# A change to a kernel

A Trainium2 kernel in raw Bass. Each change is traced through the code before it is run; then its result is given, and at the end why.

## The inputs

From the reference program:

~~~python
D_MODEL = 1024
BATCH = 1
SEQ = 256
DEPTH = 1
GRID_W = 64
CTX_LEN = 256
N_HEADS = 4
D_KEY = D_MODEL // 2
D_VAL = D_MODEL
HEAD_K = D_KEY // N_HEADS
HEAD_V = D_VAL // N_HEADS
DECAY_RANK = 16
DECAY_TAU = 16.0
CHUNK = 64
D_CONV = D_MODEL
CONV_W = 3
D_FF = ((-(-8 * D_MODEL // 3)) + 255) // 256 * 256
EPS = 1e-6
IN_SPLITS = (D_KEY, D_KEY, D_VAL, D_VAL, 2 * DECAY_RANK, D_CONV, D_CONV, D_CONV, D_MODEL, D_MODEL)
N_IN = sum(IN_SPLITS)
Q_BLOCK = 128
D_FF_2 = 2816
FFN_RES_WEIGHT = 0.5
ADA_SUBLAYERS = 3
ADA_WIDTH = ADA_SUBLAYERS * 3 * D_MODEL
MLA_HEADS = 8
MLA_Q_RANK = 256
MLA_KV_RANK = 128
MLA_NOPE = 64
MLA_ROPE = 32
MLA_V = 64
ROPE_THETA = 10000.0
CA_HEADS = 8
CA_HEAD_DIM = 64
CA_LEFT_CHUNKS = 8
CA_BAND = CA_LEFT_CHUNKS + 1
MAX_REL_DIST = 256
CA_WIDTH = CA_HEADS * CA_HEAD_DIM
MLA_OUT_WIDTH = MLA_HEADS * MLA_V
W_IN_COLS = MLA_Q_RANK + MLA_KV_RANK + MLA_ROPE + 3 * CA_WIDTH + 2 * D_MODEL
NEG_INF = -1e30
_drawn_inputs = setup_inputs
def setup_inputs(seed=0):
    out = dict(first_inputs(seed))
    for name, value in second_inputs(seed + 1).items():
        if name != "x":
            out[name + "_2"] = value
    return out
def setup_inputs(seed=0):
    import zlib
    import numpy as np
    out = dict(_drawn_inputs(seed))
    spreads = {}
    factors = {'ctx': 2.909,
     'c_ctx': 4.092,
     'b_ada': 4.261,
     'g_mix': 6.292,
     'w_dec_up': 3.168,
     'b_dec': 38.377,
     'g_head': 64.0,
     'g_ffn': 29.118,
     'g_final': 2.794,
     'mla_q_norm_2': 8.0,
     'mla_kv_norm_2': 3.252,
     'rel_bias_2': 4.617,
     'ffn2_norm_2': 3.999}
    for name, (base, spread) in spreads.items():
        noise = np.random.default_rng([zlib.crc32(name.encode()), seed]).standard_normal(out[name].shape)
        drawn = base * np.exp(spread * noise) if base else spread * noise
        out[name] = __import__('jax').numpy.asarray(drawn.astype(out[name].dtype))
    for name, factor in factors.items():
        out[name] = (out[name] * factor).astype(out[name].dtype)
    return out
~~~

## The kernel

This version passes the check below. Parts that the changes do not touch are left out, as marked.

~~~python
import math
from contextlib import ExitStack
import concourse.bass as bass
from concourse import mybir
F32 = mybir.dt.float32
F32R = mybir.dt.float32r
U32 = mybir.dt.uint32
I32 = mybir.dt.int32
ALU = mybir.AluOpType
ACT = mybir.ActivationFunctionType
AX = mybir.AxisListType
P = 128
D = 1024
T = 256
# ... lines 15 to 34 left out
P1 = ([("dd", 0)] + [("k", n) for n in range(2)] + [("v", n) for n in range(4)] + [("q", n) for n in range(2)]
      + [(s, n) for n in range(4) for s in ("cb", "cc", "ch")] + [("g", n) for n in range(4)]
      + [("conv_out", n) for n in range(4)] + [(s, n) for s in ("ga", "gb") for n in range(4)]
# ... lines 38 to 46 left out
U_K, U_V, U_Q, U_CB = (P1.index((s, 0)) for s in ("k", "v", "q", "cb"))
TOKEN_MAJOR = ("v", "g", "mix_out", "ql", "kl", "cv", "out2")
def unit_banks(base, plan):
    banks, held, before = [], {}, []
    for n, (kind, m) in enumerate(plan):
        if n == 0:
            b = [0, 7] if kind == "dd" else [0]
        elif kind in DUAL:
            b = [4, 7] if n % 2 == 0 else [5, 6]
        elif kind in ("uq", "ukv"):
            b = [0, 1, 2, 3]
        elif kind in ("bra", "brb"):
            b = [4, 5] if m % 2 == 0 else [6, 7]
        else:
            b = [4 + n % 2]
        before.append(sorted({held[x] for x in b if x in held}))
        for x in b:
            held[x] = n
        banks.append(b)
    return banks, before
BANKS1, BEFORE1 = unit_banks(0, P1)
BANKS2, BEFORE2 = unit_banks(0, P2)
DVE_EVACS = ("ch", "g", "gla_out", "mix_out", "bra", "brb", "out2")
def evac_counts(plan, start_act, start_dve):
    a, v, out = start_act, start_dve, []
    for kind, _ in plan:
        if kind in DVE_EVACS:
            v += 1
            out.append(("dve", v))
        else:
            a += 1
            out.append(("act", a))
    return out, a, v
EV1, A1, V1 = evac_counts(P1, 0, 0)
EV2, _, _ = evac_counts(P2, A1, V1)
JOBS = []
for _kind in ("mla", "ca"):
    JOBS += [(_kind, 0, (0, 2, 4, 6)), (_kind, 0, (1, 3, 5, 7))]
    JOBS += [(_kind, 1, hs) for hs in ((0, 2), (1, 3), (4, 6), (5, 7))]
NJ = len(JOBS)
ADA = []
for _blk, _col in ((0, 2), (0, 3), (0, 4), (0, 5),
                   (1, 0), (1, 1), (1, 2), (1, 3), (1, 4),
                   (1, 5), (1, 6), (1, 7),
                   (1, 8)):
    ADA += [(_blk, _col * D + 256 * n) for n in range(4)]
NADA1, NADAF, NADA2 = 16, 10, 12
ADA_P2 = NADA1 + 2 * NADAF
ADA_LAST = ADA_P2 + NADA2
ADA_FFN = [n for n in range(len(ADA)) if NADA1 <= n < ADA_P2 or n >= ADA_LAST]
ADA_MIX = [n for n in range(len(ADA)) if n not in ADA_FFN]
ADA_DVE = [n for n in range(len(ADA)) if n in ADA_FFN or ADA_P2 <= n < ADA_P2 + 4]
ADA_POOL = [n for n in range(len(ADA)) if n not in ADA_DVE]
LAST_STEPS = (0, NF - 4, NF - 3, NF - 2)
def ada_pos(n):
    return n if n < NADA1 else n - NADA1 if n < ADA_P2 else n - ADA_P2
GATE_UNITS = [0, 12, 24, 36, 48]
NORM_UNITS = {2: (4, 8), 3: (16, 20), 4: (28, 32), 5: (40, 44)}
VEC = {"g_mix": 0, "g_ffn": 8, "ffn1_norm_2": 16, "mix_norm_2": 24, "ffn2_norm_2": 32,
# ... lines 106 to 111 stand in the diff
    with ExitStack() as ctx:
        def sb(name, shape, dt=F32):
            return ctx.enter_context(nc.sbuf_tensor(name, shape, dt))
        def sem(name):
            return ctx.enter_context(nc.semaphore(name))
        X = sb("X", [P, TT, D])
        raw = [sb(f"raw{i}", [P, KD * UC]) for i in range(RING)]
        whi = [sb(f"whi{i}", [P, KD * UC], F32R) for i in range(RING)]
        wlo = [sb(f"wlo{i}", [P, KD * UC], F32R) for i in range(RING)]
        ada_raw = sb("ada_raw", [P, KD, UC])
        A_both = sb("A_both", [P, KD, 2, T], F32R)
        A_hi, A_lo = A_both[:, :, 0, :], A_both[:, :, 1, :]
        B_hi = sb("B_hi", [P, KD, T], F32R)
        B_lo = sb("B_lo", [P, KD, T], F32R)
        KB = 256
        arena = sb("arena", [P, 87 * KB])
        ones = sb("ones", [P, P])
        twin = [ctx.enter_context(nc.psum_tensor(f"twin{i}", [P, 2, 512], F32)) for i in range(4)]
        bank = [twin[i // 2][:, i % 2, :] for i in range(8)]
        def at(kb, words):
            return arena[:, int(kb * KB):int(kb * KB) + words]
        def at3(kb, *shape):
            n = math.prod(shape)
            v = at(kb, n)
            if len(shape) == 2:
                return v.rearrange("p (a b) -> p a b", a=shape[0])
            if len(shape) == 3:
                return v.rearrange("p (a b c) -> p a b c", a=shape[0], b=shape[1])
            return v
        ident = at(85, P)
        small = int(85.5 * KB)
        used = [0]
        def cols(*shape):
            n = math.prod(shape)
            v = arena[:, small + used[0]:small + used[0] + n]
            used[0] += n
            assert used[0] <= 384
            return v if len(shape) == 1 else v.rearrange("p (a b) -> p a b", a=shape[0])
        vec = cols(80)
        bcol = cols(BROWS)
        c3 = cols(KD, 3)
        shift = cols(2, KD)
        scale = cols(2, KD)
        ss = cols(16)
        rstd = cols(16)
        part8 = cols(8)
        oss = cols(8)
        orstd = cols(8)
        one = cols(1)
        mhalf = cols(4)
        trig = cols(2 * TT * HR)
# ... lines 163 to 247 left out
        dve_evac = sem("dve_evac")
# ... lines 249 to 271 left out
        as_mm = sem("as_mm")
# ... lines 273 to 361 left out
        x_part = sem("x_part")
# ... lines 363 to 375 left out
        def ada_done(n):
            if n in ADA_DVE:
                return ada_mac, KD * (ada_order(n) + 1)
            return ada_sum, ada_order(n) + 1
# ... lines 380 to 396 left out
        def unit_source(kind, n):
            w1, w2 = a["w_in"][0], a["w_in_2"][0]
            first = {"dd": (w1, DD0), "k": (w1, K0), "v": (w1, V0), "q": (w1, Q0), "g": (w1, G0), "cb": (w1, CB0),
                     "cc": (w1, CC0), "ch": (w1, CHH0), "ga": (w1, GA0), "gb": (w1, GB0),
                     "conv_out": (a["w_conv_out"][0], 0), "gla_out": (a["w_gla_out"][0], 0),
# ... lines 402 to 422 left out
        def _(sp):
# ... lines 424 to 429 left out
            def load_ada(n):
                sp.wait_ge(*ada_done(n - 1))
                sp.dma_start(ada_raw[:], ada_source(n)).then_inc(ada_landed, 16)
            def load_ffn(f):
# ... lines 434 to 445 left out
                def step(i, m):
# ... lines 447 to 449 left out
                    if f < 2:
# ... lines 451 to 453 left out
                        if n0 == NADA1 and m == 0:
                            sp.wait_ge(*ada_done(n0 - 1))
# ... lines 456 to 464 left out
                load(u0 + 3 * NF - 1, 0, w_out[:, 2 * (NF - 1):2 * NF, :], 2)
            for s, name in enumerate(("c", "c_ctx", "c_2")):
                src = a[name] if name == "c_ctx" else a[name].rearrange("o n -> (o n)")
                sp.dma_start(craw[:, s, :], src.rearrange("(p k) -> p k", k=KD)).then_inc(c_in, 16)
            for j in range(8):
                if j == 2:
                    for name, r0 in VEC.items():
                        v = a[name]
                        n = math.prod(v.shape) // P
                        src = bass.AP(tensor=v.tensor, offset=0, ap=[[P, n], [1, P]])
                        sp.dma_start(vrows[r0:r0 + n, :], src).then_inc(vec_in, 16)
                    for name, r0, n in (("b_ada", 0, 48), ("b_ada_2", 48, 72)):
                        src = bass.AP(tensor=a[name].tensor, offset=0, ap=[[P, n], [1, P]])
                        sp.dma_start(brows[r0:r0 + n, :], src).then_inc(vec_in, 16)
                sp.dma_start(ada0[j], a["w_ada"][0].rearrange("(p k) n -> p k n", k=KD)[:, :, UC * j:UC * j + UC])\
                    .then_inc(start_ada[j], 16)
                if j == 3:
                    sp.dma_start(ctxX, a["ctx"].rearrange(tok, p=P)).then_inc(x_in[0], 16)
                    sp.dma_start(X[:], a["x"].rearrange(tok, p=P)).then_inc(x_in[1], 16)
            for u, (kind, n) in enumerate(P1):
                load_unit(u, kind, n)
                if (kind, n) == ("gla_out", 0):
                    sp.wait_ge(on_done, 8)
                    sp.dma_start(Xr, a["x"].rearrange(tok, p=P)).then_inc(xr_in, 16)
            load_ffn(0)
            sp.wait_ge(x_ready, 2)
            for q, name in enumerate(("g_final", "final_norm_2")):
                if q == 0:
                    sp.dma_start(finrow[q], a[name].partition_broadcast(P)).then_inc(fin_in, 16)
            rb = a["rel_bias_2"]
            sp.dma_start(U, bass.AP(tensor=rb.tensor, offset=129 * H2, ap=[[H2, P], [1, T * H2]])).then_inc(u_in, 16)
            sp.dma_start(posi.bitcast(I32), a["positions_2"].rearrange("o (t p) -> p (o t)", p=P),
                         allow_slow_non_contiguous=True).then_inc(pos_in, 16)
            load_ffn(1)
            for n2, (kind, n) in enumerate(P2):
                load_unit(BASE_P2 + n2, kind, n)
            load_ffn(2)
            sp.wait_ge(x_ready, 6)
            sp.dma_start(finrow[1], a["final_norm_2"].partition_broadcast(P)).then_inc(fin_in, 16)
            yv = out.rearrange(tok, p=P)
            for t in range(TT):
                sp.wait_ge(out_done, t + 1)
                sp.dma_start(yv[:, t, 0:512], XN[:, t, 0:512]).then_inc(stored, 16)
                sp.wait_ge(out_act, t + 1)
                sp.dma_start(yv[:, t, 512:D], XN[:, t, 512:D]).then_inc(stored, 16)
            sp.wait_ge(stored, 64)
        def hidden_part(v, m):
            return v[:, 2 * (m % 3):2 * (m % 3) + 2, :].rearrange("p a b -> p (a b)")
        def norm_source(n):
            return ctxX if n == 0 else X[:] if n == 1 else XN
        def norm_dest(n):
            return (B_hi, B_lo) if n == 0 else (A_hi, A_lo)
# ... lines 517 to 523 stand in the diff
            return 4 + 4 * (n - 2) + 2 * (k // 4) + k % 2 + 1
        def norm_count(n, k):
            return 8 + 8 * (n - 2) + k + 1
        def low_count(n):
            return 8 * n
        def norm_fp32(n):
            return HF1[n] if n < 2 else HF
        def head_group(n2, half):
            return {6: half, 7: 2 + half, 8: 4 + half, 9: 6 + half}.get(n2)
        def score_bank(j):
            return 3 if j % 2 and j < NJ - 2 else 6
        def job_slot(n2, half):
            return 2 * (n2 - 10) + half if 10 <= n2 < 18 else None
        def gla_pass(g):
            d, p = divmod(g, 2)
            return d, p, [c if d == 0 else NC - 1 - c for c in range(NC)]
        def middle_and_last(d):
            return (CH // 2 - 1, CH - 1) if d == 0 else (CH // 2, 0)
        def state(g, n):
            return Eb[g] if n == 0 else later_S[g % 2][n - 1]
        def kv_order(g, n):
            return 6 * (g // 2) + 2 * n + g % 2 + 1
        def q_order(g):
            return 2 * (g % 2) + g // 2 + 1
        def pair3(v):
            return v.rearrange("p (h t) -> p h t", h=2)
        @block.gpsimd
        def _(pool):
            n_chain = [0]
            def link(ins):
                n_chain[0] += 1
                ins.then_inc(pool_chain, 1)
                pool.wait_ge(pool_chain, n_chain[0])
            def root(dst, src, width):
                link(nc.gpsimd.tensor_scalar(dst, src, 1.0 / width, EPS, ALU.mult, ALU.add))
                return nc.gpsimd.tensor_tensor(dst, dst, mhalf[:, 0:dst.shape[1]], ALU.pow)
            def gate_bias(r):
                blk, c0 = ADA[GATE_UNITS[r]]
                b = a["b_ada"] if blk == 0 else a["b_ada_2"]
                pool.dma_start(GR, b[0, c0:c0 + D].partition_broadcast(P)).then_inc(gr_in, 16)
            def negative_root(dst, src):
                return nc.gpsimd.tensor_tensor(dst, src, mhalf[:, 0:dst.shape[1]], ALU.pow)
            def norm(n):
                for t in range(TT):
                    c = 2 * n + t
                    pool.wait_ge(sq_done, c + 1)
                    root(rstd[:, c:c + 1], ss[:, c:c + 1], D).then_inc(rstd_done, 1)
            def split_norm(n):
                pool.wait_ge(part_done, 1 if n == 2 else 2)
                p0 = PARTIAL[n]
                part = ss[:, p0:p0 + TT]
                link(nc.gpsimd.tensor_scalar(part, part, EPS, None, ALU.add))
# ... lines 576 to 605 left out
            def load_ada(n):
                if n:
                    pool.wait_ge(*ada_done(n - 1))
                else:
                    pool.wait_ge(as_mm, 1)
# ... lines 611 to 627 left out
            nc.gpsimd.memset(ones[:], 1.0)
# ... lines 629 to 681 left out
        def _(act):
# ... lines 683 to 763 left out
            def evac1(u):
                kind, n = P1[u]
                eng, count = EV1[u]
# ... lines 767 to 785 left out
                elif kind == "conv_out":
# ... lines 787 to 848 left out
            def gla_front(u):
                if u == U_K:
# ... lines 851 to 853 left out
                if u == U_K + 1:
# ... lines 855 to 859 left out
                if u == U_V:
                    decays(2)
                    decays(3)
                if u == U_V + 2:
                    for g in range(4):
                        ctx_key_tokens(g)
                if u == U_V + 3:
# ... lines 867 to 1042 left out
                    head_squares()
            partial_squares(2)
            evac1(N1 - 1)
            squares(2)
            modulate(2)
            ffn(0)
            piece_squares(0)
            modulate(3)
            ffn(1)
            piece_squares(1)
            modulate(4)
            second()
            squares(5)
            modulate(5)
            ffn(2)
            piece_squares(2)
            for t in range(TT):
                act.wait_ge(frs_done, 2 + t + 1)
                act.wait_ge(xg_piece, 4 + 2 * t + 2)
                run(XN[:, t, 512:D], xg[:, t, 512:D], scale=rstd[:, 14 + t:15 + t]).then_inc(out_act, 1)
        @block.tensor
        def _(pe):
            def mm(o, l, r, start, stop, **kw):
                return nc.tensor.matmul(o, l, r, start=start, stop=stop, **kw)
            def three(o, w, x, stat_w, first, last, **kw):
                (wh, wl), (xh, xl) = w, x
                for j, (p, q) in enumerate(((wh, xh), (wh, xl), (wl, xh))):
                    l, r = (p, q) if stat_w else (q, p)
                    ins = mm(o, l, r, first and j == 0, last and j == 2, **kw)
                return ins
            def step_product(u, o, x, half, token_major, k, start, w0=None, check=True):
                s = ring(u)
                wh = whi[s][:].rearrange("p (k w) -> p k w", k=KD)
                wl = wlo[s][:].rearrange("p (k w) -> p k w", k=KD)
                ms = slice(P * half, P * half + P)
                if token_major:
                    w, xx = (wh[:, k, :], wl[:, k, :]), (x[0][:, k, ms], x[1][:, k, ms])
                else:
                    ws = ms if w0 is None else slice(w0, w0 + P)
                    w, xx = (wh[:, k, ws], wl[:, k, ws]), (x[0][:, k, :], x[1][:, k, :])
                return three(o, w, xx, not token_major, start, k == KD - 1, skip_group_check=not check)
            def product(u, o, x, half, token_major, w0=None):
                for k in range(KD):
                    ins = step_product(u, o, x, half, token_major, k, k == 0, w0)
                return ins
            def first_product(u, o, x, halves, token_major, low, before, w0=None):
                each = 1 if low is hlo_done and before >= low_count(2) else 2
                for b in range(KD // each):
                    pe.wait_ge(low, before + (2 * b + 2 if low is hlo_done and each == 2 else b + 1))
                    for half in range(halves):
                        for k in range(each * b, each * b + each):
                            ins = step_product(u, o[:, T * half:T * half + T], x, half, token_major, k,
# ... lines 1095 to 1107 stand in the diff
                            pe.wait_ge(xn_done, 2 * n + t + 1)
                        if n == 0 and t == 0 and b == 2:
                            pe.wait_ge(vec_done, 1)
                        if n == 0 and t == 0 and b == 3:
                            pe.wait_ge(ada0_row, 1)
                        if n == 1 and t == 0 and b == 3:
                            pe.wait_ge(h_done, 1)
                        for kk in range(2):
                            k = 2 * b + kk
                            c = T * kk + P * t
                            ins = nc.tensor.transpose(bank[norm_bank(n, b)][:, c:c + P], src[:, t, P * k:P * k + P],
                                                      ident)
                        if t == TT - 1:
                            ins.then_inc(tr_done, 1)
                if n >= 2:
                    keep_warm({2: 4, 5: 5}.get(n, 3), 3)
            def gate(r):
                g0 = GATE_UNITS[r]
                pe.wait_ge(*ada_done(g0 + 3))
                pe.wait_ge(gr_in, 16 * (r + 1))
                for x in range(2):
# ... lines 1129 to 1141 stand in the diff
                    pe.wait_ge(evac_sem[eng], count)
            def decay_products(g):
                d, p, order = gla_pass(g)
                if g == 0:
                    pe.wait_ge(dec_in, 32)
                    pe.wait_ge(consts, 1)
                    pe.wait_ge(act_evac, EV1[0][1])
                if g >= 2:
                    pe.wait_ge(z_min, 2 * (g - 2) + 2)
                for s in range(2):
                    for h in range(2):
                        c = HK * (2 * p + h)
                        ins = mm(bank[2 * (g % 2) + s][:, T * h:T * h + T], wdec[:, d, c:c + HK], ddT[:, 1 - s, :],
                                 True, True)
                    ins.then_inc(zd_mm, 1)
            def turn_keys(g, src, done):
                src = pair3(src)
                for t in range(TT):
                    for h in range(2):
                        c = P * (2 * t + h)
                        ins = nc.tensor.transpose(bank[g][:, c:c + P], src[:, h, P * t:P * t + P], ident)
                ins.then_inc(done, 1)
            def ctx_state(g):
                d, p, order = gla_pass(g)
                pe.wait_ge(ktc_sb, g + 1)
                if g >= 2:
                    pe.wait_ge(s0_ready, g - 1)
                for h in range(2):
                    c = HV * (2 * p + h)
                    for t in range(TT):
                        ins = mm(bank[6 + g % 2][:, HV * h:HV * h + HV], k_tokc[g][:, t, h, :], v_c[:, t, c:c + HV],
                                 t == 0, t == TT - 1)
                ins.then_inc(s0_mm, 1)
            def chunk_state(g, n):
                d, p, order = gla_pass(g)
                c = order[n]
                t, off = c // 2, CH * (c % 2)
                rows = slice(off, off + CH)
                pe.wait_ge(kt_sb, g + 1)
                if n:
                    pe.wait_ge(v_add, kv_order(g, n - 1))
                elif g < 2:
                    pe.wait_ge(s0_ready, g + 3)
                else:
                    pe.wait_ge(sc_ready, g - 1)
                for h in range(2):
                    v0 = HV * (2 * p + h)
                    ins = mm(bank[6 + g % 2][:, HV * h:HV * h + HV], k_tok[g][rows, t, h, :],
                             v_l[rows, t, v0:v0 + HV], True, True)
                ins.then_inc(kv_mm, 1)
            def scores(g):
                d, p, order = gla_pass(g)
                q3, k3 = pair3(Qb[g]), pair3(Lb[g])
                pe.wait_ge(qm_done, q_order(g))
                pe.wait_ge(v_add, kv_order(g, 2))
                for h in range(2):
                    for c in range(NC):
                        for x in range(2):
                            js = CH * c + CH // 2 * x
                            i0, ni = (CH * c, CH) if x == d else (js, CH // 2)
                            r0, c0 = js % P, P * (2 * (c // 2) + h) + i0 % P
                            ins = mm(bank[6 + g % 2][r0:r0 + CH // 2, c0:c0 + ni], k3[:, h, js:js + CH // 2],
                                     q3[:, h, i0:i0 + ni], True, True)
                ins.then_inc(sc_mm, 1)
            def inside_chunks(g):
                d, p, order = gla_pass(g)
                pe.wait_ge(sc_ready, g + 1)
                for t in range(TT):
                    for h in range(2):
                        c = HV * (2 * p + h)
                        mm(bank[2 * t + p][:, HV * h:HV * h + HV], scT[g % 2][:, t, h, :], v_l[:, t, c:c + HV],
                           d == 0 and h == 0, False, skip_group_check=True)
            def between_chunks(g):
                d, p, order = gla_pass(g)
                q3 = pair3(Qb[g])
                pe.wait_ge(s_scaled, kv_order(g, 2))
                for t in range(TT):
                    for h in range(2):
                        for c in (2 * t, 2 * t + 1):
                            S = state(g, order.index(c))
                            off = CH * (c % 2)
                            ins = mm(bank[2 * t + p][off:off + CH, HV * h:HV * h + HV],
                                     q3[:, h, CH * c:CH * c + CH], S[:, HV * h:HV * h + HV], False, True,
# ... lines 1225 to 1241 stand in the diff
                slot = 2 * (u - U_Q) + half
                if slot in (0, 1):
                    pe.wait_ge(act_evac, EV1[U_Q - 1][1])
                    ctx_state(2 * slot)
                    ctx_state(2 * slot + 1)
                if slot in (2, 3, 4):
                    chunk_state(0, slot - 2)
                    chunk_state(1, slot - 2)
                if slot == 5:
                    scores(0)
                    scores(1)
                if slot == 6:
                    inside_chunks(0)
                    inside_chunks(1)
                if slot in (7, 8):
                    between_chunks(slot - 7)
                if slot in (9, 10, 11):
                    chunk_state(2, slot - 9)
                    chunk_state(3, slot - 9)
                if slot == 12:
                    scores(2)
                    scores(3)
                if slot == 13:
                    inside_chunks(2)
                    inside_chunks(3)
                if slot in (14, 15):
                    between_chunks(slot - 12)
            def ffn(f):
                u0, n0 = BASE_FFN[f], NF * f
                def up_step(u, b, half, k):
                    s = ring(u)
                    ws = slice(P * half, P * half + P)
                    wh = whi[s][:].rearrange("p (k w) -> p k w", k=KD)[:, k, ws]
                    wl = wlo[s][:].rearrange("p (k w) -> p k w", k=KD)[:, k, ws]
                    o = bank[b + half]
                    pair = A_both[:, k, :, :].rearrange("p s t -> p (s t)")
                    if k:
                        mm(o[:, 0:T], wl, A_hi[:, k, :], False, False, skip_group_check=True)
                        return mm(o[:], wh, pair, False, k == KD - 1, skip_group_check=True)
                    mm(o[:], wh, pair, True, False, skip_group_check=True)
                    return mm(o[:, 0:T], wl, A_hi[:, k, :], False, False, skip_group_check=True)
                def up(u, i, b):
                    pe.wait_ge(lo_ready, lin(3, i, u + 1))
                    for half in range(2):
                        for k in range(KD):
                            ins = up_step(u, b, half, k)
                    ins.then_inc(unit_used, 1)
                def first_up(u, b, before):
                    for k in range(KD):
                        pe.wait_ge(hlo_done, before + k + 1)
                        for half in range(2):
# ... lines 1293 to 1326 left out
                down(u0 + 2, NF - 1, NF - 1, False, True)
            def second():
                def job(slot):
                    if slot < NJ:
                        kind, t, heads = JOBS[slot]
                        K = P * (t + 1)
                        if slot >= 2:
                            pe.wait_ge(js_sb, slot if slot == NJ - 1 else slot - 1)
                        for x, h in enumerate(heads):
                            if kind == "mla":
                                l, r = qT2[0:QH, h, P * t:P * t + P], kT2[0:QH, h, 0:K]
                            else:
                                rows = slice(64 * (h % 2), 64 * (h % 2) + 64)
                                l, r = caq[rows, h // 2, P * t:P * t + P], cak[rows, h // 2, 0:K]
                            ins = mm(bank[score_bank(slot)][:, K * x:K * x + K], l, r, True, True)
                        ins.then_inc(js_mm, 1)
                    if 2 <= slot < NJ + 2:
                        j = slot - 2
                        pe.wait_ge(jp_done, j + 1)
                        if j:
                            pe.wait_ge(jt_sb, j)
                        for c in range(4):
                            ins = nc.tensor.transpose(bank[7][:, P * c:P * c + P], Pb[j % 2][:, P * c:P * c + P], ident)
                        ins.then_inc(jt_mm, 1)
                    if 3 <= slot < NJ + 3:
                        j = slot - 3
                        kind, t, heads = JOBS[j]
                        pe.wait_ge(jt_sb, j + 1)
                        o = bank[t + 2 * (kind == "ca")]
                        v = vm if kind == "mla" else cav
                        for x, h in enumerate(heads):
                            for kt in range(t + 1):
                                c = P * (x * (t + 1) + kt)
                                ins = mm(o[:, VD * h:VD * h + VD], pT[j % 2][:, c:c + P], v[:, kt, VD * h:VD * h + VD],
                                         kt == 0, kt == t)
                        ins.then_inc(jo_mm, 1)
                def out_group(kk, m):
                    pe.wait_ge(osb_done, kk + 1)
                    b = bank[6] if kk == 0 else bank[m]
                    if kk == 0 and m == 0:
                        pe.wait_ge(js_sb, NJ)
                    if kk == 0 and m == 1:
                        pe.wait_ge(olo_done, 1)
                    o = osb if kk == 0 else osb2
                    for x in range(2):
                        for t in range(TT):
                            f0 = P * (2 * m + x)
                            ins = nc.tensor.transpose(b[:, T * x + P * t:T * x + P * t + P], o[:, t, f0:f0 + P], ident)
                    ins.then_inc(ot_tr, 1)
                for n2, (kind, n) in enumerate(P2):
                    u = BASE_P2 + n2
                    b = BANKS2[n2]
# ... lines 1379 to 1384 stand in the diff
                        k0, nk, w = (0, 2, 768) if kind == "uq" else (2, 1, 1024)
                        pe.wait_ge(lat_lo, 1)
                        wh = whi[s][:, 0:nk * w].rearrange("p (k w) -> p k w", k=nk)
                        wl = wlo[s][:, 0:nk * w].rearrange("p (k w) -> p k w", k=nk)
                        for t in range(TT):
                            ts = slice(P * t, P * t + P)
                            for x in range(2):
                                cs = slice(x * w // 2, (x + 1) * w // 2)
                                for k in range(nk):
                                    ins = three(bank[2 * t + x][:, 0:w // 2], (wh[:, k, cs], wl[:, k, cs]),
                                                (B_hi[:, k0 + k, ts], B_lo[:, k0 + k, ts]), False,
                                                k == 0, k == nk - 1)
                        ins.then_inc(unit_used, 1)
                    elif kind in ("bra", "brb"):
                        kk = kind == "brb"
                        if n == 0 and not kk:
                            pe.wait_ge(jt_sb, NJ)
                        wh = whi[s][:].rearrange("p (k w) -> p k w", k=4)
                        wl = wlo[s][:].rearrange("p (k w) -> p k w", k=4)
                        for m in range(4):
                            for k in range(4):
                                if m == 0 and n == 0 and k % 2 == 0:
                                    pe.wait_ge(olo_done, 2 * kk + k // 2 + 1)
                                cs = slice(P * m, P * m + P)
                                ins = three(bank[b[m // 2]][:, T * (m % 2):T * (m % 2) + T],
                                            (wh[:, k, cs], wl[:, k, cs]),
                                            (B_hi[:, 4 * kk + k, :], B_lo[:, 4 * kk + k, :]), True,
                                            k == 0, k == 3)
                        ins.then_inc(unit_used, 1)
                    else:
                        first = {"ql": (hlo_done, low_count(4)), "out2": (mglo_done, 4)}
                        if kind in first and n == 0:
                            first_product(u, bank[b[0]], A, 2, True, *first[kind]).then_inc(unit_used, 1)
                            continue
                        for half in range(2):
                            o = bank[1][:, 0:T] if half and (kind, n) == ("out2", 3) else \
                                bank[b[0]][:, T * half:T * half + T]
                            ins = product(u, o, A, half, kind in TOKEN_MAJOR)
                            if half:
                                ins.then_inc(unit_used, 1)
                            elif (kind, n) == ("out2", 3):
                                ins.then_inc(half_out, 1)
                            after_half(n2, half, job, out_group)
                    if kind == "ukv":
                        after_half(n2, 0, job, out_group)
                        after_half(n2, 1, job, out_group)
                    if (kind, n) == ("bra", 1):
                        out_group(1, 0)
                        out_group(1, 1)
            def after_half(n2, half, job, out_group):
                if n2 == 3 and half == 0:
                    pe.wait_ge(lat_n, 1)
# ... lines 1437 to 1443 left out
                        ins = nc.tensor.transpose(bank[7][:, P * t:P * t + P], klS[:, t, 0:KVR], ident)
                    ins.then_inc(lat_tr, 1)
                g = head_group(n2, half)
                if g is not None:
                    if g < 4:
                        pe.wait_ge(rope_done, 1)
                    else:
                        pe.wait_ge(rope_done, 2)
                        pe.wait_ge(act_evac, EV2[P2.index(("ukv", 0))][1])
                    if g >= 2:
                        pe.wait_ge(qk_sb, g - 1)
                    else:
                        pe.wait_ge(lat_hi, 1)
                    src = qf if g < 4 else kf
                    for h in range(2):
                        for t in range(TT):
                            c = P * (2 * h + t)
                            ins = nc.tensor.transpose(bank[6 + g % 2][0:QH, c:c + P], src[:, t, 2 * (g % 4) + h, :],
                                                      ident)
                    ins.then_inc(qk_tr, 1)
                slot = job_slot(n2, half)
                if slot is not None:
                    if slot == 0:
                        pe.wait_ge(qk_sb, 8)
                        pe.wait_ge(act_evac, EV2[P2.index(("ukv", 0))][1])
                    job(slot)
                    if slot in (13, 14):
                        out_group(0, slot - 13)
            pe.wait_ge(c_silu, 1)
            for j in range(8):
                if j == 4:
                    pe.wait_ge(ident_done, 1)
                    pe.wait_ge(vec_in, 16 * (len(VEC) + 2))
                    nc.tensor.transpose(bank[6][:, 0:NVEC], vrows[0:NVEC, :], ident[0:NVEC, 0:NVEC])
                    nc.tensor.transpose(bank[6][:, P:P + BROWS], brows[0:BROWS, :], ident[0:BROWS, 0:BROWS])\
                        .then_inc(vec_tr, 1)
                if j == 6:
                    norm(0)
                pe.wait_ge(start_ada[j], 16)
                for k in range(KD):
                    ins = mm(bank[j // 2][0:2, UC * (j % 2):UC * (j % 2) + UC], c3[:, k, 0:2], ada0[j][:, k, :],
                             k == 0, k == KD - 1)
                if j % 2:
                    ins.then_inc(ada0_mm, 1)
            for k in range(16):
                if k % 4 == 0:
                    pe.wait_ge(ada0_row, k // 4 + 1)
                ins = nc.tensor.transpose(bank[7][:, 2 * k:2 * k + 2], arow[:, P * k:P * k + P], ident[0:2, 0:2])
            ins.then_inc(as_mm, 1)
            norm(1)
            for u, (kind, n) in enumerate(P1):
# ... lines 1495 to 1500 stand in the diff
                if kind == "dd":
                    for x, low in ((1, 0), (0, 8)):
                        ins = first_product(u, bank[b[x]], (A, B)[x], 1, False, hlo_done, low, 0)
                    ins.then_inc(unit_used, 1)
                    continue
                first = {"conv_out": (vlo_done, 0), "gla_out": (onlo_done, 0), "mix_out": (mglo_done, 0)}
                if kind in first and n == 0:
                    first_product(u, bank[b[0]], x, 2, kind in TOKEN_MAJOR, *first[kind]).then_inc(unit_used, 1)
                    continue
                for half in range(2):
                    o = bank[1][:, 0:T] if half and (kind, n) == ("mix_out", 3) else \
                        bank[b[0]][:, T * half:T * half + T]
                    ins = product(u, o, x, half, kind in TOKEN_MAJOR)
                    if kind in DUAL:
                        ins = product(u, bank[b[1]][:, T * half:T * half + T], B, half, kind in TOKEN_MAJOR)
                    if half:
                        ins.then_inc(unit_used, 1)
                    elif (kind, n) == ("mix_out", 3):
                        ins.then_inc(half_out, 1)
                    gla(u, half)
                if kind == "ga":
                    pe.wait_ge(gt_done, n + 1)
                    if n >= 2:
                        pe.wait_ge(onlo_done, n - 1)
                    for m in range(2):
                        for t in range(TT):
                            c = T * m + P * t
                            f0 = HV * n + P * m
                            ins = nc.tensor.transpose(bank[6 + n % 2][:, c:c + P], on[:, t, f0:f0 + P], ident)
                    ins.then_inc(ont_tr, 1)
            norm(2)
            ffn(0)
            norm(3)
            ffn(1)
            norm(4)
            second()
            norm(5)
            ffn(2)
        @block.vector
        def _(dve):
            n_chain = [0]
            def link(ins):
                n_chain[0] += 1
                ins.then_inc(dve_chain, 1)
                dve.wait_ge(dve_chain, n_chain[0])
            def tt(o, x, y, op):
                return nc.vector.tensor_tensor(o, x, y, op)
            def ts(o, x, s1, s2, op0, op1=ALU.bypass):
                if s2 is None:
                    return nc.vector.tensor_scalar(o, x, s1, None, op0)
                return nc.vector.tensor_scalar(o, x, s1, s2, op0, op1)
# ... lines 1552 to 1560 left out
            def adapt(n, i, dst, blk):
                s = 0 if blk == 0 else 2
                arrived, count = ada_landing(n)
                dve.wait_ge(arrived, lin(16, i, count))
# ... lines 1565 to 1571 left out
            def columns(n, b, gain, bias0, src):
                dve.wait_ge(as_mm, max(1, n))
# ... lines 1574 to 1686 left out
            def residual(u, n, b, count, old):
# ... lines 1688 to 1694 left out
                dve.wait_ge(dve_evac, count)
# ... lines 1696 to 1758 left out
            def decayed_keys(g):
                d, p = divmod(g, 2)
                dve.wait_ge(act_evac, EV1[U_K + p][1])
# ... lines 1762 to 1799 left out
            def gla_front(u):
                if u == U_K:
# ... lines 1802 to 1805 left out
                if u == U_K + 1:
# ... lines 1807 to 1810 left out
                if u == U_V:
# ... lines 1812 to 1905 left out
            def bias_col(n):
                blk, c0 = ADA[NORM_UNITS[n][0]]
# ... lines 1908 to 2085 left out
            columns(2, column_bank(2), VEC["g_ffn"], bias_col(2), (0,))
# ... lines 2087 to 2089 left out
            columns(3, column_bank(3), VEC["ffn1_norm_2"], bias_col(3), (0,))
# ... lines 2091 to 2094 left out
            columns(4, column_bank(4), VEC["mix_norm_2"], bias_col(4), (0,))
# ... lines 2096 to 2098 left out
            columns(5, column_bank(5), VEC["ffn2_norm_2"], bias_col(5), (0,))
# ... lines 2100 to 2102 left out
def turn_parts():
    left, parts = 2 * math.pi, []
    for _ in range(4):
# ... lines 2106 to 2108 left out
        parts.append(p)
        left -= p
    return parts
# ... lines 2112 to 2131 left out
~~~

## The check

Each version is built for the chip and then run in the instruction-level simulator with its race detector on. The run must end, and the outputs must be finite and agree with the reference within bounds. A version can fail by a data race, a semaphore race, a deadlock, NaN or inf, wrong values, a read of memory that it has not written, or a refusal by the build. The simulator fills memory that was never written with NaN and refuses most reads of bytes that still belong to an earlier tile.

## Change 1, to the kernel above

~~~diff
--- before.py
+++ after.py
@@ -106,6 +106,8 @@
        "b_dec": 40, "w_conv": 48, "mla_q_norm_2": 72, "mla_kv_norm_2": 74}
 NVEC = 75
 PARTIAL = {2: 0, 5: 2}
+SUMS_IN_BUBBLE = {2: (1,), 3: (0, 1), 4: (0, 1), 5: (1,)}
+KEEP_BANK = {2: 0, 3: 6, 5: 6}
 BROWS = 48 + 72
 ADA2_STEP = [1, 3, 5, 7]
 def build(nc, a, out):
@@ -517,7 +519,7 @@
         def norm_bank(n, b):
             return {0: (4, 5, 6, 0), 1: (1, 2, 3, 4), 2: (5, 6, 7, 2), 5: (4, 6, 7, 2)}.get(n, (4, 5, 6, 2))[b]
         def column_bank(n):
-            return 7 if n in (3, 4) else 3
+            return {2: 3, 5: 0}.get(n, 7)
         def gate_bank(r):
             return {0: 6, 3: 2}.get(r, 4)
         def h_count(n, k):
@@ -1095,13 +1097,17 @@
                                                k == 0 and half == 0, w0, False)
                 return ins
             A, B = (A_hi, A_lo), (B_hi, B_lo)
-            def keep_warm(b, count):
+            def keep_warm(b, count, c=0):
                 for _ in range(count):
-                    mm(bank[b][:, 0:P], ones[:], ones[:], True, True)
+                    mm(bank[b][:, c:c + P], ones[:], ones[:], True, True)
             def norm(n):
                 src = norm_source(n)
                 if n >= 2:
-                    shift_and_scale(n, column_bank(n))
+                    column_sums(n, SUMS_IN_BUBBLE[n])
+                if n in (2, 5):
+                    keep_warm(KEEP_BANK[n], 6)
+                if n == 3:
+                    keep_warm(KEEP_BANK[n], 5)
                 for t in range(TT):
                     for b in range(4):
                         if b == 0:
@@ -1129,13 +1135,17 @@
                     c = UC * ada_pos(g0) + 512 * x
                     ins = mm(bank[gate_bank(r) + x][:], ones[:], acc[:, c:c + 512], True, True)
                 ins.then_inc(gr_mm, 1)
-            def shift_and_scale(n, b):
-                pe.wait_ge(*ada_done(NORM_UNITS[n][1] + 3))
-                for x in range(2):
+            def column_sums(n, parts):
+                b = column_bank(n)
+                for x in parts:
+                    pe.wait_ge(*ada_done(NORM_UNITS[n][x] + 3))
                     for k in range(KD):
+                        if n == 3 and k % 2 == 0:
+                            keep_warm(KEEP_BANK[n], 1)
                         c = UC * ada_pos(NORM_UNITS[n][x]) + P * k
                         ins = mm(bank[b][:, KD * x + k:KD * x + k + 1], acc[:, c:c + P], one, True, True)
-                ins.then_inc(as_mm, 1)
+                if 1 in parts:
+                    ins.then_inc(as_mm, 1)
             def wait_banks(u, before, ev):
                 for v in before:
                     eng, count = ev[v]
@@ -1225,17 +1235,13 @@
                                      skip_group_check=True)
                 ins.then_inc(ox_mm, 1)
             def gla(u, half):
-                if (u, half) == (U_K, 0):
-                    decay_products(0)
-                    decay_products(1)
-                if (u, half) == (U_K + 1, 0):
-                    decay_products(2)
-                    decay_products(3)
-                if (u, half) == (U_V + 2, 0):
+                if u in (U_K, U_K + 1):
+                    decay_products(2 * (u - U_K) + half)
+                if (u, half) == (U_V + 2, 1):
                     pe.wait_ge(ek_done, 4)
                     for g in range(4):
                         turn_keys(g, Eb[g], ktc_tr)
-                if (u, half) == (U_V + 3, 0):
+                if (u, half) == (U_V + 3, 1):
                     for g in range(4):
                         pe.wait_ge(ktc_sb, g + 1)
                         turn_keys(g, Lb[g], kt_tr)
@@ -1379,6 +1385,8 @@
                     s = ring(u)
                     if (kind, n) == ("out2", 0):
                         gate(3)
+                        column_sums(5, (0,))
+                        keep_warm(0, 8, T)
                     pe.wait_ge(lo_ready, u + 1)
                     wait_banks(n2, BEFORE2[n2], EV2)
                     if kind in ("uq", "ukv"):
@@ -1495,6 +1503,8 @@
                 b = BANKS1[u]
                 if kind == "mix_out" and n == 0:
                     gate(0)
+                if kind == "conv_out" and n == 0:
+                    column_sums(2, (0,))
                 pe.wait_ge(lo_ready, u + 1)
                 wait_banks(u, BEFORE1[u], EV1)
                 x = B if kind in ("conv_out", "gla_out") else A
~~~

### Trace

1. The hunks, in order.
   - `SUMS_IN_BUBBLE`, `KEEP_BANK`: new tables naming which parts norms 2 to 5 sum inside `norm`, and banks 0, 6, 6.
   - `column_bank`: norm 2 bank 3, norm 5 bank 0 (was 3), norms 3 and 4 bank 7.
   - `keep_warm` gains a column offset `c`. `norm` calls `column_sums`, then 6 (n=2, 5) or 5 (n=3) dummy matmuls ahead of the transposes.
   - `shift_and_scale` becomes `column_sums(n, parts)`: a wait per part, `as_mm` raised only with part 1, and dummies inside for n=3.
   - `gla`: decay products one per half; both `turn_keys` groups go to half 1.
   - `out2` 0: part 0 of norm 5 and `keep_warm(0, 8, T)`.
   - `conv_out` 0: part 0 of norm 2, into bank 3.

2. Are the sums complete, with the right count? Norm 2 takes part 0 at `conv_out` 0 and part 1 in `norm(2)`; norms 3 and 4 take both inside; norm 5 takes part 0 at `out2` 0 and part 1 inside. Each norm runs part 1 once, so `as_mm` goes 1, 2, 3, 4, 5, and `dve.wait_ge(as_mm, max(1, n))` asks for 2 to 5. Part 0 is issued earlier on the same queue. The Trainium skill's TensorE page states that MATMULs complete in program order, so the part 1 increment covers part 0.

3. Does each sum wait for its bytes? Part x waits for `ada_done(NORM_UNITS[n][x] + 3)`.
   - Norm 2: units 4..7 then 8..11, positions 4 to 11.
   - Norm 5: units 40..43 then 44..47, also positions 4 to 11 (`n - 36`).
   - Norm 3: units 16..23, positions 0..7.
   - Norm 4: units 28..35, positions 12..19.
   Columns reach `256*4 + 128*7 + 127` at the first part of norm 2, exactly four units. Units 4..11 and 40..47 are in `ADA_POOL`, so one counter, `ada_sum`, serves both parts. Reads move earlier or stay, so a writer reusing `acc` after `as_mm` or a later gate stays behind them.

4. Can the earlier waits block? At `conv_out` 0, PE now waits for unit 7. Pool's printed `load_ada` waits on `ada_done(n - 1)` or `as_mm` 1, which is raised before phase 1. At `out2` 0 it waits for unit 43, just after `gate(3)` has waited for 39. The Pool program that runs between these units is left out. No printed line makes units 4..7 or 40..43 depend on PE work after these points.

5. The decay move. Before, (U_K, 0) issued g=0 and 1, and (U_K+1, 0) issued 2 and 3. Now `2 * (u - U_K) + half` gives 0, 1, 2, 3 at (1,0), (1,1), (2,0), (2,1): same order, same `zd_mm` totals of 2 per g. Banks are 0/1 for even g and 2/3 for odd g. g=2 waits `z_min` 2 and g=3 waits 4, so bank reuse keeps its wait. Can it hang? Within a unit PE has no wait between its halves, since `lo_ready` and `wait_banks` come first. Moving to half 1 therefore needs nothing new from ACT or DVE.

6. Does something take unit 1's evacuation as proof that `decay_products(1)` is done? It now follows `unit_used` of unit 1. `decayed_keys` does wait on `act_evac` for `U_K + p`, but the results themselves carry `zd_mm`. The consumers' `zd_mm` waits are left out; no printed consumer lacks one.

7. Key turns. (U_V+2, 1) waits `ek_done` 4, then writes banks 0..3. (U_V+3, 1) waits `ktc_sb` g+1 before rewriting bank g. Slot 0 is at `U_Q`, one unit later, and `ctx_state` waits `ktc_sb`; `chunk_state` waits `kt_sb`. All four turn groups still precede those. Their order on PE is intact.

8. `out2` 0 and bank 0. The bank held MLA outputs for t=0, then `out_group(1, 0)` transposes. `brb` 0 waits `olo_done` 3 and 4 (kk=1, k=0 and 2), that is, until the second group's low parts exist, hence bank 0 is read. `out2` consumes the merged branches, so `brb` lies ahead on the queue. `gate(3)` writes banks 2 and 3, which explains why norm 5 left bank 3. Sums take columns 0..7 and the dummies 256..383. Does `start=True` of a dummy destroy the sums? The Trainium skill's PSUM page says `first_mm` clears bits over the bank, not data; every product here is single, so nothing accumulates later. `out2` 3 uses bank 1, and `norm(5)` adds columns 8..15. Bank 0's sums survive until `columns(5)`.

9. `norm(5)` dummies in bank 6 run before `xn_done`. Who still reads bank 6? `brb` or `bra` used 6/7. `out2` 0 waited `mglo_done` 4, which needs all branch outputs merged, so those reads are done. The DVE read of column bank 0 after `as_mm` 5 meets no PE write: transposes use 4, 6, 7, 2 and the final dummies use 5.

10. `norm(2)` dummies in bank 0: its last printed users are the GLA outputs, and `ga` units wait `gt_done` and transpose `on` before this point. `mix_out` 3 uses bank 1, `gate(0)` uses 6 and 7. Closed. `norm(3)` dummies in bank 6 precede `xn_done`: the ffn bank layout is left out. Bank 7, a sibling, was already written there before that wait by `shift_and_scale`, and `gate_bank` gives 4/5 for the ffn gates. That suggests up banks 4..7 and down banks 0..3, where the last down waits for hidden values; the deciding lines are left out.

11. `conv_out` 0 and bank 3. `between_chunks` writes bank `2*t + p`, so bank 3 holds t=1, heads 2 and 3. The last is slot 15, at u = 7 + 7 = 14. `conv_out` 0 is u = 25 (dd 0, k 1-2, v 3-6, q 7-8, conv parts 9-20, g 21-24). Has bank 3 been read by then? The printed `gt_done` waits are at `ga`, u = 29 onward, too late to help. At u = 24 PE has waited for the evacuation of unit 22, a `g` on DVE. If DVE normalises the heads into `on` before its `g` evacuations, that wait covers the bank 3 reads, because DVE is strict FIFO. The order of `on` on DVE and of `head_squares` on ACT is left out. If those reads came after unit 22, this would be a race on bank 3.

12. After `conv_out` 0, does anything overwrite bank 3 columns 0..7? Conv and output units use 4/5, `ont` transposes 6/7, `mix_out` 3 bank 1, norm 2 transposes 5, 6, 7, 2. No printed line does.

13. Operand legality: dummies are 128x128 fp32 into 128 columns, within one bank (256+128 = 384). The sums have the same shapes as before. `ones` is filled at start by Pool and is already used by `gate(0)`.

14. Weighing. Counts, banks and waits close for nearly all sites. The riskiest access is the early sum into bank 3, resting on the DVE wait for unit 22; next is the bank 6 dummies of `norm(3)`. Eleven units separate the last GLA product from it, and the norm 5 bank was moved where a clash existed. The forecast is a pass, with a bank 3 race as the chief alternative.

Verdict before the run: it passes the check (chance of passing: 66 in 100).

### Result

The version passed the check. It also gave the right result on a Trainium2 chip.

## Why change 1 passed

A near version failed with a data race:

~~~text
PsumBankConflict: PSUM bank conflict (core 0): PE WRITE(twin2) and the earlier DVE READ(twin2) both use PSUM bank 5, partitions 0-31, and nothing orders them: the earlier instruction is DVE instruction #235 and engine PE is only synchronized with DVE instructions through #232.
Prior Instruction I-9297 : DVE TensorTensor wait:S[x_part]>=1 out=[dt.float32@arena_set+20736:[[22272, 128], [1, 512]]] in=[dt.float32@twin2_set+512:[[1024, 128], [1, 512]], dt.float32@arena_set+5632:[[22272, 128], [0, 2], [1, 256]]] op=AluOpType.mult  update:S[dve_evac]++1
[cut]
~~~

From that version to this one:

~~~diff
--- before.py
+++ after.py
@@ -108,5 +108,5 @@
 PARTIAL = {2: 0, 5: 2}
 SUMS_IN_BUBBLE = {2: (1,), 3: (0, 1), 4: (0, 1), 5: (1,)}
-KEEP_BANK = {2: 5, 3: 6, 5: 6}
+KEEP_BANK = {2: 0, 3: 6, 5: 6}
 BROWS = 48 + 72
 ADA2_STEP = [1, 3, 5, 7]
@@ -1098,7 +1098,7 @@
                 return ins
             A, B = (A_hi, A_lo), (B_hi, B_lo)
-            def keep_warm(b, count):
+            def keep_warm(b, count, c=0):
                 for _ in range(count):
-                    mm(bank[b][:, 0:P], ones[:], ones[:], True, True)
+                    mm(bank[b][:, c:c + P], ones[:], ones[:], True, True)
             def norm(n):
                 src = norm_source(n)
@@ -1387,5 +1387,5 @@
                         gate(3)
                         column_sums(5, (0,))
-                        keep_warm(0, 8)
+                        keep_warm(0, 8, T)
                     pe.wait_ge(lo_ready, u + 1)
                     wait_banks(n2, BEFORE2[n2], EV2)
~~~

The place most likely to break was the block of six dummy matmuls opening `norm(2)`. They are issued before `pe.wait_ge(xn_done, 2 * n + t + 1)`, so only earlier waits protect their bank.

`KEEP_BANK = {2: 0, ...}` puts them in bank 0. Its last printed users are the GLA outputs. The `ga` units issue `pe.wait_ge(gt_done, n + 1)` and transpose `on` well before `norm(2)`, and `mix_out` 3 sends its second half to bank 1. The lines that raise `gt_done` are left out, so full closure there is likely.

The near version had `2: 5`. Its message names a PE write and DVE instruction #235, a 512-column read of bank 5 that raises `dve_evac`, with PE synchronized only through #232. That read is likely a `mix_out` evacuation. In the kernel before the change, norm 2's writes to bank 5 were transposes behind `xn_done`.

The near version also called `keep_warm(0, 8)` at `out2` 0. That would overwrite the norm 5 sums in columns 0 to 7 of bank 0 (not run to that fault). Offset `T` moves the dummies to columns 256 to 383.

The rule, two engines on one bank unordered, is in the message and the Trainium skill's PSUM page.

The trace in hindsight. The forecast was right. Step 10 decided it, closing `norm(2)` on bank 0 through `gt_done`; step 8 closed the offset `T`.

Step 5 is false in "PE has no wait between its halves": `gla(u, half)` runs there, and `decay_products(2)` at (2,0) waits `z_min` 2.

Step 9 is false in "`out2` 0 waited `mglo_done` 4": 4 is the base, and `first_product` waits 5 to 8, which strengthens its conclusion.

Steps 4, 6, 10 and 11 rest partly on left-out lines; step 10's ffn bank layout and step 14's "where a clash existed" are guesses. The pass settles for the simulator the bank 3 and bank 6 doubts.

To carry over. When dummy matmuls are placed ahead of a wait that guarded later writes, check the last reader of their PSUM bank against waits already passed, and check that their columns miss any live sums in that bank.
